# A change to a kernel

A Trainium2 kernel in raw Bass. Each change is traced through the code before it is run; then its result is given, and at the end why.

## The inputs

From the reference program:

~~~python
D_MODEL = 2048
BATCH = 1
SEQ = 512
DEPTH = 2
DEC_BATCH = 1
DEC_SEQ = 32
PAST_LEN = 512
CHUNK = 64
Q_BLOCK = 128
N_ATT_LAYERS = (DEPTH + 1) // 2
N_POOL_LAYERS = DEPTH // 2
H_A = 8
DQK = 64
DV_A = 2 * DQK
W_A = H_A * DV_A
H_B = 8
Q_LORA = 512
KV_LORA = 512
NOPE_DIM = 128
ROPE_DIM = 64
V_DIM = 128
W_B = H_B * V_DIM
ROPE_THETA = 10000.0
W_ATT = W_A + W_B
ATT_SPLITS = [W_A, 2 * W_A, 3 * W_A, 3 * W_A + Q_LORA, 3 * W_A + Q_LORA + KV_LORA,
              3 * W_A + Q_LORA + KV_LORA + ROPE_DIM]
IN_ATT = 3 * W_A + Q_LORA + KV_LORA + ROPE_DIM + W_ATT
POOL_WINDOWS = (2, 4, 8, 16)
N_POOL_GROUPS = 4
W_C = D_MODEL
POOL_GW = W_C // N_POOL_GROUPS
POOL_STATE = max(POOL_WINDOWS) - 1
EPS = 1e-6
SUBLN_EPS = 1e-5
NEG_INF = -1e30
DIFF_SCALE = DQK ** -0.5
MLA_SCALE = (NOPE_DIM + ROPE_DIM) ** -0.5
kernel_name = "chunk_causal_diffattn_mla_pool_stream_step"
~~~

The reference program's inputs, by name, type and shape:

~~~text
x_prompt: float32 [1, 512, 2048]
x_sample: float32 [1, 32, 2048]
c_prompt: float32 [1, 2048]
c_sample: float32 [1, 2048]
cache_diff_k: float32 [1, 1, 512, 8, 128]
cache_diff_v: float32 [1, 1, 512, 8, 128]
cache_mla_ckv: float32 [1, 1, 512, 512]
cache_mla_kpe: float32 [1, 1, 512, 64]
state_pool: float32 [1, 1, 15, 2048]
g_norm: float32 [2, 2048]
w_ada: float32 [2, 2048, 6144]
b_ada: float32 [2, 6144]
w_in_att: float32 [1, 2048, 6208]
w_out_att: float32 [1, 2048, 2048]
lam_q1: float32 [1, 64]
lam_k1: float32 [1, 64]
lam_q2: float32 [1, 64]
lam_k2: float32 [1, 64]
g_subln: float32 [1, 128]
g_qa: float32 [1, 512]
w_uq: float32 [1, 512, 8, 128]
w_uqr: float32 [1, 512, 8, 64]
w_uk: float32 [1, 512, 8, 128]
w_uv: float32 [1, 512, 8, 128]
g_kva: float32 [1, 512]
w_in_pool: float32 [1, 2048, 4096]
w_grp_pool: float32 [1, 4, 512, 512]
scale_pool: float32 [1, 2048]
w_out_pool: float32 [1, 2048, 2048]
g_final: float32 [2048]
~~~

## The kernel

This version passes the check below. Parts that the changes do not touch are left out, as marked.

~~~python
from contextlib import ExitStack
import math
import numpy as np
import concourse.bass as bass
from concourse import mybir
F32 = mybir.dt.float32
F32R = mybir.dt.float32r
ALU = mybir.AluOpType
ACT = mybir.ActivationFunctionType
AX = mybir.AxisListType
P = 128
D = 2048
KT = D // P
NP, NS = 512, 32
R = NP + NS
HALF = R // 2
PAST = 512
HEADS = 8
QT = NP // P
KTS = PAST // P + 1
SKEYS = PAST + NS
LORA = 512
LT = LORA // P
ZT = 32
ZQ, ZK, ZV = 8, 16, 24
GT = 16
ADA_PE = 20
ADA_P0 = 12
ADA_P1 = 48
ADA_T = 96
DQK = 64
LAM_INIT = 0.8 - 0.6 * math.exp(-0.3 * 0)
EPS, SUB_EPS = 1e-6, 1e-5
DIFF_SCALE = DQK ** -0.5
MLA_SCALE = (128 + 64) ** -0.5
MASKED = -float(2 ** 100)
WIN = (2, 4, 8, 16)
PAD = 15
PIN_BYTES = 4 * (3 * (2 * PAD + R) + R + 16)
G_KPE = ADA_PE
G_Z = G_KPE + 1
G_GATE = G_Z + ZT
G_OUT = G_GATE + GT
G_PIN = G_OUT + KT
G_GRP = G_PIN + 2 * KT
G_POUT = G_GRP + 4
G_END = G_POUT + KT
CHUNKS = ADA_PE // 4
RING = 6
def turn_of(g):
    return g // 2 - (G_KPE // 2 - 1)
class Tally:
    def __init__(self, sem):
        self.sem, self.base, self.k, self.t, self.per = sem, 0, 0, None, 0
    def loop(self, t, per):
        self.base, self.k, self.t, self.per = self.base + self.k, 0, t, per
    def end(self, count):
        assert self.k == self.per, (self.k, self.per)
        self.base, self.k, self.t, self.per = self.base + self.per * count, 0, None, 0
    def inc(self, ins):
        ins.then_inc(self.sem, 1)
        self.k += 1
        return self.base + self.k + (self.per * self.t if self.t is not None else 0)
def program(nc, xT, cT, cB, w_ada_pe, w_ada_dve, bada, gnorm, w_kpe, w_z, w_gate, w_out, w_pin, w_grp, w_pout,
# ... lines 65 to 67 left out
    g_scr = nc.dram_tensor("gate_scratch", (GT, P, R), F32, kind="Internal").ap()
    d_scr = nc.dram_tensor("pool_d_scratch", (KT, P, R), F32, kind="Internal").ap()
    pg_scr = nc.dram_tensor("pool_gate_scratch", (KT, P, R), F32, kind="Internal").ap()
    keep = ExitStack()
    with keep:
        def sb(name, shape, dt=F32, scope=keep):
            return scope.enter_context(nc.sbuf_tensor(name, shape, dt))
        def sem(name):
            return keep.enter_context(nc.semaphore(name))
        h_hi = sb("h_hi", [P, KT, R], F32R)
        h_lo = sb("h_lo", [P, KT, R], F32R)
        w_raw = sb("w_raw", [P, 2, D])
# ... lines 80 to 96 left out
        pool_last = sb("pool_last", [P, KT, 2, PAD])
# ... lines 98 to 104 left out
        PS = keep.enter_context(nc.psum_tensor("banks", [P, 8, 512], F32))
# ... lines 106 to 162 left out
        pt = sb("pt", [P, 2, QT, NP], scope=ml_loop)
# ... lines 164 to 196 left out
        rs8 = sb("rs8", [HEADS, R], scope=dif)
        sel_row = sb("sel_row", [HEADS, HEADS, P], scope=dif)
        dif.close()
        consts_in = sem("consts_in"); x_in = sem("x_in"); cond_in = sem("cond_in"); condb_in = sem("condb_in")
        raw_in = [sem(f"raw_in{s}") for s in range(2)]
        ring_in = [sem(f"ring_in{i}") for i in range(RING)]
        adr_in = [sem(f"adr_in{s}") for s in range(2)]
# ... lines 204 to 206 left out
        mm_done = sem("mm_done")
# ... lines 208 to 211 left out
        dve_step = sem("dve_step"); act_step = sem("act_step"); ada_row = sem("ada_row"); ada_turned = sem("ada_turned"); x_normed = sem("x_normed"); ones_ready = sem("ones_ready")
        staged = sem("staged"); stored = [sem(f"stored{s}") for s in range(2)]
        kpe_ready = sem("kpe_ready"); lam_ready = sem("lam_ready"); lam_exp = sem("lam_exp"); lam_sum = sem("lam_sum")
        out_done = sem("out_done")
        dv, ac = Tally(dve_step), Tally(act_step)
# ... lines 217 to 235 left out
        pg_stored = sem("pg_stored"); grp_in = sem("grp_in"); pg_in = [sem(f"pg_in{n}") for n in range(4)]; d_upper = sem("d_upper"); y_upper = sem("y_upper"); grp_mm = sem("grp_mm")
        grp_y = sem("grp_y"); d_split = sem("d_split"); y_ready = sem("y_ready"); y_fin = sem("y_fin"); pool_pre_in = sem("pool_pre_in"); pad_zero = sem("pad_zero"); pad_free = sem("pad_free"); qps_free = sem("qps_free")
        y_stored = [sem(f"y_stored{s}") for s in range(2)]
        def vchain(dve, ins):
            dve.wait_ge(dve_step, dv.inc(ins))
        def achain(act, ins):
            act.wait_ge(act_step, ac.inc(ins))
        def pairs(ap):
            return ap.rearrange("(t s) p n -> s t p n", s=2)
        def tile_of(pair, s, t):
            return pair[s, bass.ds(t, 1)].rearrange("t p n -> p (t n)")
        def at(ap, k):
            return ap[:, bass.ds(k, 1), :].rearrange("p k r -> p (k r)")
        GROUP_ROWS = ((0, slice(0, NP)), (1, slice(NP, R)))
        def scaled_x(n, t, s):
            return at(x, 4 * t + s) if n == 0 else (stage[:, 0], stage[:, 1], w2[:, 0:R], w4[:, 0:R])[s]
        d_halves = [(h_hi[:, 4 * g:4 * g + 4], h_lo[:, 4 * g:4 * g + 4]) for g in range(1, 4)] + [(d_hi3, d_lo3)]
# ... lines 253 to 255 left out
        CONSTS = 16 * 16
        block = keep.enter_context(nc.Block())
        @block.sync
        def _(sp):
            sp.dma_start(cond_t[:], cT).then_inc(cond_in, 16)
            def load_w(src, slot, ready=None):
                if ready is not None:
                    sp.wait_ge(split_ready, ready)
                sp.dma_start(w_raw[:, slot], src).then_inc(raw_in[slot], 16)
            def load_ada(pair_slot, src, used=None):
                if used is not None:
                    sp.wait_ge(adr_used, used)
                sp.dma_start(w_adr[:, pair_slot], src).then_inc(adr_in[pair_slot], 16)
            for g in range(ADA_PE):
                if g >= RING:
                    sp.wait_ge(mm_done, g - RING + 1)
                sp.dma_start(ring[g % RING], w_ada_pe[g]).then_inc(ring_in[g % RING], 16)
                if g == 0:
                    sp.dma_start(cond_b[:], cB.to_broadcast((P, 2 * D)).rearrange("p (a d) -> p a d", a=2)).then_inc(condb_in, 16)
                if g < ADA_P0:
                    load_ada(g % 2, w_ada_dve[g], g - 1 if g >= 2 else None)
                if g == 1:
                    sp.dma_start(x[:], xT).then_inc(x_in, 16)
            sp.wait_ge(mm_done, G_KPE - 1)
            load_w(w_kpe, G_KPE % 2)
# ... lines 281 to 303 left out
            def load_mla_w(t):
                for s in range(2):
                    sp.dma_start(wq[:, s].rearrange("p c d -> p (c d)"), tile_of(uq2, s, t)).then_inc(ml_w_in, 16)
                    sp.dma_start(wk[:, s].rearrange("p c d -> p (c d)"), tile_of(uk2, s, t)).then_inc(ml_w_in, 16)
                    sp.dma_start(wkT[:, s], tile_of(ukT2, s, t)).then_inc(ml_w_in, 16)
                sp.dma_start(wr[:].rearrange("p c d -> p (c d)"),
                             w_uqr[bass.ds(t, 1)].rearrange("t p n -> p (t n)")).then_inc(ml_w_in, 16)
                sp.dma_start(wv[:].rearrange("p c d -> p (c d)"),
                             w_uv2[bass.ds(t, 1)].rearrange("t p n -> p (t n)")).then_inc(ml_w_in, 16)
            def load_mla_g(t):
                for s in range(2):
                    sp.dma_start(sg[:, s], tile_of(g2, s, t + HEADS // 2)).then_inc(ml_v_in, 16)
# ... lines 316 to 334 left out
            def load_qk(t):
                for s in range(2):
                    sp.dma_start(qd[:, s], tile_of(z2, s, t + ZQ // 2)).then_inc(df_a_in, 16)
                    sp.dma_start(kd[:, s], tile_of(z2, s, t + ZK // 2)).then_inc(df_a_in, 16)
                    sp.dma_start(kcs[:, s], tile_of(kc2, s, t)).then_inc(df_a_in, 16)
            def load_v(t):
                for s in range(2):
                    sp.dma_start(vd[:, s], tile_of(z2, s, t + ZV // 2)).then_inc(df_vd_in, 16)
            def load_vc(t):
                for s in range(2):
                    sp.dma_start(vcs[:, s], vc2[s, bass.ds(t, 1)].rearrange("t p j e -> p (t j) e")).then_inc(df_v_in, 16)
# ... lines 346 to 357 left out
            load_w(w_out[2], G_OUT % 2, G_OUT + 2 - G_KPE)
            sp.wait_ge(df_fin, HEADS)
            sp.dma_start(cond_b[:], cB.to_broadcast((P, 2 * D)).rearrange("p (a d) -> p a d", a=2)).then_inc(condb_in, 16)
            for s in range(2):
                load_ada(s, w_ada_dve[ADA_P0 + ADA_P1 + s])
            sp.dma_start(x[:, 0:4], xT[:, 0:4]).then_inc(x_in, 16)
            load_w(w_out[3], (G_OUT + 1) % 2, G_OUT + 3 - G_KPE)
            sp.dma_start(x[:, 4:KT], xT[:, 4:KT]).then_inc(x_in, 16)
            with sp.Fori(0, KT // 2 - 2) as t:
                for s in range(2):
                    load_w(tile_of(wo2, s, t + 2), (G_OUT + s) % 2, 2 * t + 4 + G_OUT - G_KPE + s)
            with sp.Fori(0, KT) as t:
                for s in range(2):
                    load_w(tile_of(wp2, s, t), (G_PIN + s) % 2, 2 * t + G_PIN - G_KPE + s)
            for g in range(4):
                load_w(w_grp[g], (G_GRP + g) % 2, G_GRP - G_KPE + g)
                sp.wait_ge(d_stored, 16 * (4 * g + 4))
                if g:
                    sp.wait_ge(d_split, 4 * g)
                sp.dma_start(d_raw[:], d_scr[4 * g:4 * g + 4].rearrange("t p r -> p t r")).then_inc(grp_in, 16)
                sp.wait_ge(pg_stored, 16 * (4 * g + 4))
                for n in range(4):
                    if g:
                        sp.wait_ge(grp_y, 4 * (g - 1) + n + 1)
                    sp.dma_start(pg[:, n], pg_scr[4 * g + n]).then_inc(pg_in[n], 16)
            with sp.Fori(0, KT // 2) as t:
                for s in range(2):
                    load_w(tile_of(wy2, s, t), (G_POUT + s) % 2, 2 * t + G_POUT - G_KPE + s)
            for k in range(KT):
                sp.wait_ge(y_fin, k + 1)
                sp.dma_start(y_out[k], x[:, k]).then_inc(y_stored[k % 2], 16)
            sp.wait_ge(out_done, 16)
            for s in range(2):
                sp.wait_ge(y_stored[s], 16 * KT // 2)
        @block.gpsimd
        def _(pool):
            pool.memset(ones[:], 1.0).then_inc(ones_ready, 1)
            for dst, src in ((cos_t, cosT), (sin_t, sinT), (swap_t, swap), (id_t, ident), (sel_col, selc),
                             (bada_t, bada), (gnorm_t, gnorm), (rcount_t, rcount), (lamsel_t, lamsel), (pool_pre, poolT)):
                pool.dma_start(dst[:], src).then_inc(consts_in, 16)
            for dst, src in ((scale_v, scale_pool), (gfin_v, gfin), (gsub_v, gsub), (gqa_v, gqa), (gkva_v, gkva)):
                pool.dma_start(dst, src).then_inc(consts_in, 16)
            pool.dma_start(lam_in[:], lamv.to_broadcast((P, 4 * DQK)).rearrange("p (a d) -> p a d", a=4)).then_inc(consts_in, 16)
            pool.wait_ge(split_ready, 1)
            for k in range(KT):
# ... lines 403 to 416 left out
            def add_squares(n):
                pool.wait_ge(ssq_zero, n)
                with pool.Fori(0, KT // 2) as t:
                    for s in range(2):
                        pool.wait_ge(sq_ready, 2 * t + (KT * n + s + 1))
                        pool.tensor_tensor(ssq[:], ssq[:], stage[:, s], ALU.add).then_inc(sq_added, 1)
                        pool.wait_ge(sq_added, 2 * t + (KT * n + s + 1))
# ... lines 424 to 428 left out
        def _(pe):
            def small(out, lhsT, rhs, start, stop):
                return pe.matmul(out, lhsT, rhs, start=start, stop=stop)
            def row_sums(n):
                if n == 0:
                    pe.wait_ge(ones_ready, 1)
                pe.wait_ge(sq_added, KT * (n + 1))
                for a in range(2):
                    m = small(PS[:, (6 if n else 2) + a, 0:HALF], ones[:], ssq[:, a * HALF:(a + 1) * HALF], True, True)
                m.then_inc(var_ready, 1)
            pe.wait_ge(cond_ready, 1)
            def ada_turn(c):
                if c == 0:
                    pe.wait_ge(consts_in, CONSTS)
                pe.wait_ge(ada_row, c + 1)
                for q in range(4):
                    f = 2 * (4 * c + q)
                    m = pe.transpose(PS[:, 1, f:f + 2], stage[0:2, 1, q * P:(q + 1) * P], id_t[0:2, 0:2])
                m.then_inc(ada_turned, 1)
            for g in range(ADA_PE):
# ... lines 449 to 452 left out
                for k in range(4):
                    m = small(PS[0:2, 0, :], cond_t[:, 4 * (g % 4) + k, :], ring[g % RING][:, k * 512:(k + 1) * 512],
                              g % 4 == 0 and k == 0, g % 4 == 3 and k == 3)
                m.then_inc(mm_done, 1)
                if g % 4 == 1 and c:
                    ada_turn(c - 1)
                if g == ADA_PE - 6:
                    row_sums(0)
            def tile_products(slot, k, first, last):
                ks = slice(k * P, (k + 1) * P)
                for i, (w, h) in enumerate(((w_hi, h_hi), (w_hi, h_lo), (w_lo, h_hi))):
                    for a in range(2):
                        m = small(PS[:, 2 * slot + a, 0:HALF], w[:, slot, ks], h[:, k, a * HALF:(a + 1) * HALF],
                                  first and i == 0, last and i == 2)
                return m
            def big_tile(slot, h_wait=None):
                for k in range(KT):
                    if h_wait is not None:
                        pe.wait_ge(h_ready, h_wait + k + 3)
                    m = tile_products(slot, k, k == 0, k == KT - 1)
                m.then_inc(mm_done, 1)
            def big_wait(g, twice_t=0, t=0):
                pe.wait_ge(split_ready, twice_t + (g - G_KPE + 2))
                pe.wait_ge(acc_free[g % 2], t + turn_of(g))
            def big_loop(g0, first, end):
                with pe.Fori(first, end) as t:
                    for s in range(2):
                        big_wait(g0 + s, 2 * t, t)
                        big_tile((g0 + s) % 2)
            ada_turn(CHUNKS - 1)
            big_wait(G_KPE)
            big_tile(G_KPE % 2, 0)
            big_loop(G_Z, 0, ZT // 2)
            big_loop(G_GATE, 0, GT // 2)
            for s in range(2):
                pe.wait_ge(acc_free[s], turn_of(G_OUT + (G_OUT + s) % 2))
            pe.wait_ge(lat_step, 2 * (2 * LT - 1))
            pe.wait_ge(adr_used, ADA_P0 + ADA_P1)
# ... lines 491 to 501 left out
            with pe.Fori(0, HEADS // 2) as t:
# ... lines 503 to 530 left out
                        m = small(PS[:, 4, f:f + NS], wkT[:, s, c * P:(c + 1) * P], qn[:, s, NP:R], True, True)
                m.then_inc(ml_item, 1)
                def scores(u):
                    s, i = u // QT, u % QT
                    n, b = P * (i + 1), u % 4
                    if u >= 4:
                        pe.wait_ge(ml_exp, 8 * t + u - 3)
                    qs, e = slice(P * i, P * i + P), slice(DQK * s, DQK * s + DQK)
                    small(PS[:, b, 0:n], qn[:, s, qs], kn[:, s, 0:n], True, False)
                    small(PS[:, b, n - DQK:n], maskq_t[:], maskk_t[:], False, False)
                    small(PS[:, b, 0:n], qpe[e, qs], kpe[e, 0:n], False, True).then_inc(ml_score, 1)
                def turn(u):
                    i = u % QT
                    pe.wait_ge(ml_norm, 8 * t + u + 1)
                    if u >= 2:
                        pe.wait_ge(ml_ptev, 8 * t + u - 1)
                    for j in range(i + 1):
                        m = pe.transpose(PS[:, 4 + u % 2, j * P:(j + 1) * P], px[:, u % 3, j * P:(j + 1) * P], id_t[:])
                    m.then_inc(ml_tr, 1)
                def values(s):
                    pe.wait_ge(ml_ptev, 8 * t + 4 * s + 4)
                    for j in range(QT):
                        m = small(PS[:, 6 + s, P * j:NP], vb[:, j, s * P:(s + 1) * P], pt[:, s, j, P * j:NP],
                                  j == 0, j == QT - 1)
                    m.then_inc(ml_pv, 1)
# ... lines 556 to 572 left out
            SPLIT = HALF
# ... lines 574 to 606 left out
            with pe.Fori(0, HEADS // 2) as t:
# ... lines 608 to 616 left out
                    m.then_inc(df_vt, 1)
                pe.wait_ge(df_a_in, 96 * t + 96)
                def scores(u):
                    s, i = u // QT, u % QT
                    n = P * (i + 1)
                    if u >= 2:
                        pe.wait_ge(df_exp, 8 * t + u - 1)
                    for e in range(2):
                        b, es = 2 * (u % 2) + e, slice(DQK * e, DQK * e + DQK)
                        small(PS[:, b, 0:n], qd[es, s, P * i:P * i + P], kd[es, s, 0:n], True, False)
                        m = small(PS[:, b, n - DQK:n], maskq_t[:], maskk_t[:], False, True)
                    m.then_inc(df_score, 1)
                def turn(u):
                    i = u % QT
                    pe.wait_ge(df_norm, 8 * t + u + 1)
                    if u >= 2:
                        pe.wait_ge(df_ptev, 8 * t + u - 1)
                    for j in range(i + 1):
                        m = pe.transpose(PS[:, 4 + u % 2, j * P:(j + 1) * P], pxd[:, u % 3, 0, j * P:(j + 1) * P], id_t[:])
                    m.then_inc(df_tr, 1)
                def values(s):
                    if s == 0:
                        pe.wait_ge(df_vrev, 2 * t + 2)
                    pe.wait_ge(df_ptev, 8 * t + 4 * s + 4)
                    for j in range(QT):
                        m = small(PS[:, 6 + s, P * j:NP], vr[:, s, j, :], ptd[:, s, j, P * j:NP], j == 0, j == QT - 1)
                    m.then_inc(df_pv, 1)
                def sample_scores():
                    for s in range(2):
                        for e in range(2):
                            r, es = 32 * (2 * s + e), slice(DQK * e, DQK * e + DQK)
                            q = qd[es, s, NP:R]
                            small(PS[r:r + 32, 0, 0:HALF], q, kcs[es, s, 0:HALF], True, True)
                            small(PS[r:r + 32, 1, 0:PAST - HALF], q, kcs[es, s, HALF:PAST], True, True)
                            m = small(PS[r:r + 32, 1, PAST - HALF:HALF], q, kd[es, s, NP:R], True, True)
                    m.then_inc(dfs_score, 1)
# ... lines 653 to 739 left out
        def parts(ap_rows):
            return ((0, slice(0, HALF), slice(0, HALF), 0), (1, slice(0, NP - HALF), slice(HALF, NP), 0),
                    (1, slice(NP - HALF, HALF), slice(NP, R), 1))
        @block.scalar
        def _(act):
# ... lines 745 to 748 left out
            def square(k, dst):
                act.activation(dst, at(x, k), ACT.Square).then_inc(sq_ready, 1)
            def root(n):
                act.activation(act_tmp[0:1, n + 2:n + 3], ones[0:1, 0:1], ACT.Sqrt)
                act.wait_ge(var_eps, n + 1)
                act.activation(rstd[:], rstd[:], ACT.Sqrt).then_inc(std_ready, 1)
# ... lines 755 to 771 left out
            def affine(n):
                with act.Fori(0, KT // 4) as t:
                    for s in range(4):
                        act.wait_ge(xn_ready, 4 * t + (KT * n + s + 1))
                        for c, r in GROUP_ROWS:
                            ins = act.activation(at(h_hi, 4 * t + s)[:, r], scaled_x(n, t, s)[:, r], ACT.Identity,
                                                 bias=mod[:, c, bass.ds(4 * t + (3 * KT * n + s), 1)])
                        ins.then_inc(hf_ready, 1)
# ... lines 780 to 784 left out
            def load_ada(t, s, a):
                act.wait_ge(adr_used, 2 * t + (a + 1))
                act.dma_start(w_adr[:, a % 2], tile_of(wd2, s, t + (a // 2 + 1))).then_inc(adr_in[a % 2], 16)
            def store_loop(g0, first, end, func, out2, base, ada=None):
                with act.Fori(first, end) as t:
                    for s in range(2):
                        if ada is not None:
                            load_ada(t, s, ada + s)
                        slot = (g0 + s) % 2
                        act.wait_ge(mm_done, 2 * t + (g0 + s + 1))
                        act.activation(rows(stage[:, s]), acc[slot], func).then_inc(acc_free[slot], 1)
                        act.wait_ge(acc_free[slot], t + turn_of(g0 + s + 2))
                        act.dma_start(tile_of(out2, s, t), stage[:, s]).then_inc(stored[s], 16)
                    for s in range(2):
                        act.wait_ge(stored[s], 16 * t + (base + 16))
# ... lines 800 to 810 left out
            with act.Fori(0, HEADS // 2) as t:
# ... lines 812 to 815 left out
                act.wait_ge(ml_item, 6 * t + 5)
                act.activation(vb[:].rearrange("p (a j) e -> p a (j e)", a=2), PS[:, 2:4, :], ACT.Copy).then_inc(ml_ev_a, 1)
                for u in range(8):
                    n = P * (u % QT + 1)
                    if u >= 3:
                        act.wait_ge(ml_tr, 8 * t + u - 2)
                    act.wait_ge(ml_max, 8 * t + u + 1)
# ... lines 823 to 834 left out
            with act.Fori(0, HEADS // 2) as t:
                for s in range(2):
                    act.wait_ge(df_vt, 2 * t + s + 1)
                    act.activation(vr[:, s, 0:QT, :].rearrange("p j e -> p (j e)"), PS[:, 6, :], ACT.Copy)
                    act.activation(vr[0:NS, s, QT, :], PS[0:NS, 7, 0:P], ACT.Copy).then_inc(df_vrev, 1)
                for u in range(8):
                    n, slot = P * (u % QT + 1), u % 3
                    if u >= 3:
                        act.wait_ge(df_tr, 8 * t + u - 2)
                    act.wait_ge(df_max, 8 * t + u + 1)
# ... lines 845 to 865 left out
            act.activation(rs8[:], rs8[:], ACT.Sqrt).then_inc(df_std, 1)
            act.wait_ge(condb_in, 32)
            act.activation(cond_b[:], cond_b[:], ACT.Silu).then_inc(condb_ready, 1)
            def gated(t, g0, n, gate_tile, ada=None):
                for s in range(2):
                    if ada is not None:
                        load_ada(t, s, ada + s)
                    slot = (g0 + s) % 2
                    act.wait_ge(mm_done, 2 * t + (g0 + s + 1))
                    act.wait_ge(sq_added, 2 * t + (KT * n + s - 1))
                    for bank, cols, r, c in parts(R):
                        ins = act.activation(stage[:, s, r], PS[:, 2 * slot + bank, cols], ACT.Identity,
                                             scale=mod[:, c, bass.ds(2 * t + (gate_tile + s), 1)])
                    ins.then_inc(acc_free[slot], 1)
                    act.wait_ge(x_new, 2 * t + (KT * (n - 1) + s + 1))
                    square(2 * t + s, stage[:, s])
# ... lines 882 to 885 left out
            root(1)
            affine(1)
            act.wait_ge(pad_zero, 1)
            with act.Fori(0, KT) as t:
                us, gs = G_PIN % 2, (G_PIN + 1) % 2
                act.activation(u_ext[:, PAD + NP:2 * PAD + NP], at(pool_pre, t), ACT.Copy)
                act.wait_ge(mm_done, 2 * t + (G_PIN + 1))
                for bank, cols, r, c in parts(R):
                    off = PAD + r.start + PAD * c
# ... lines 895 to 897 left out
                act.dma_start(d_scr[bass.ds(t, 1)].rearrange("t p r -> p (t r)"), d_st[:]).then_inc(d_stored, 16)
                act.wait_ge(mm_done, 2 * t + (G_PIN + 2))
                act.activation(rows(stage[:, 1]), acc[gs], ACT.Silu).then_inc(acc_free[gs], 1)
                act.wait_ge(acc_free[gs], t + turn_of(G_PIN + 3))
                act.dma_start(pg_scr[bass.ds(t, 1)].rearrange("t p r -> p (t r)"), stage[:, 1]).then_inc(pg_stored, 16)
                act.wait_ge(pg_stored, 16 * t + 16)
            act.dma_start(pool_out, pool_last[:]).then_inc(out_done, 16)
            act.wait_ge(mm_done, G_GRP)
            def upper_d(g):
                act.wait_ge(grp_in, 16 * g + 16)
                for k in range(4):
                    act.activation(d_halves[g][0][:, k], d_raw[:, k], ACT.Copy).then_inc(d_upper, 1)
            upper_d(0)
            for q in range(KT):
                act.wait_ge(grp_y, q + 1)
                act.activation(h_hi[:, q], stage[:, q % 2], ACT.Copy).then_inc(y_upper, 1)
                if q % 4 == 0 and q < KT - 4:
# ... lines 915 to 919 left out
        def _(dve):
            dve.memset(ssq[:], 0.0).then_inc(split_ready, 1)
            dve.wait_ge(split_ready, 1)
            def row_scale(n):
                dve.wait_ge(var_ready, n + 1)
                sums = PS[:, 6:8, 0:HALF] if n else PS[:, 2:4, 0:HALF]
                dve.tensor_scalar(rows(rstd[:]), sums, 1.0 / D, EPS, ALU.mult, ALU.add).then_inc(var_eps, 1)
                if n < 2:
                    dve.memset(ssq[:], 0.0).then_inc(ssq_zero, 1)
                    dve.wait_ge(ssq_zero, n + 1)
                dve.wait_ge(std_ready, n + 1)
                vchain(dve, dve.reciprocal(rstd[:], rstd[:]))
            def add_bias(a, b):
                for c in range(2):
                    ins = dve.tensor_tensor(mod[:, c, a:b], mod[:, c, a:b], bada_t[:, a:b], ALU.add)
                vchain(dve, ins)
            def fold_scale(n):
                a = (3 * n + 1) * KT
                for c in range(2):
                    ins = dve.scalar_tensor_tensor(out=aff[:, c, :], in0=mod[:, c, a:a + KT], scalar=1.0,
                                                   in1=gnorm_t[:, n, :], op0=ALU.add, op1=ALU.mult)
                vchain(dve, ins)
            def split(g, t2=0, t=0):
                slot = g % 2
                dve.wait_ge(raw_in[slot], 16 * t + 16 * (g // 2 + 1 - ADA_PE // 2))
                dve.wait_ge(mm_done, t2 + (g - 1))
                vchain(dve, dve.tensor_copy(w_hi[:, slot], w_raw[:, slot]))
                dve.tensor_tensor(w_lo[:, slot], w_raw[:, slot], w_hi[:, slot].bitcast(F32),
                                  ALU.subtract).then_inc(split_ready, 1)
            def make_h(n):
                with dve.Fori(0, KT // 4) as t:
                    dve.wait_ge(h_ready, 4 * t + (KT * n + 2))
                    def scaled(s):
                        for c, r in GROUP_ROWS:
                            src, dst, scale = at(x, 4 * t + s)[:, r], scaled_x(n, t, s)[:, r], aff[:, c, bass.ds(4 * t + s, 1)]
                            if n == 0:
                                ins = dve.tensor_scalar(dst, src, scale, None, ALU.mult)
                            else:
                                ins = dve.scalar_tensor_tensor(out=dst, in0=src, scalar=scale, in1=rstd[:, r],
                                                               op0=ALU.mult, op1=ALU.mult)
                        ins.then_inc(xn_ready, 1)
                    def lower(s):
                        dve.wait_ge(hf_ready, 4 * t + (KT * n + s + 1))
                        for c, r in GROUP_ROWS:
                            ins = dve.scalar_tensor_tensor(out=at(h_lo, 4 * t + s)[:, r], in0=scaled_x(n, t, s)[:, r],
                                                           scalar=mod[:, c, bass.ds(4 * t + (3 * KT * n + s), 1)],
                                                           in1=at(h_hi, 4 * t + s)[:, r].bitcast(F32),
                                                           op0=ALU.add, op1=ALU.subtract)
                        ins.then_inc(h_ready, 1)
# ... lines 969 to 974 left out
                dve.wait_ge(h_ready, KT * (n + 1) + 2)
            def ada_tile(a, t2, t):
                slot = a % 2
                dve.wait_ge(adr_in[slot], 16 * t + 16 * (a // 2 + 1))
                for c in range(2):
                    ins = dve.tensor_tensor_reduce(ada_junk, w_adr[:, slot], cond_b[:, c, :], 1.0, 0.0, ALU.mult, ALU.add,
                                                   ada_acc[:, c:c + 1])
                    if c == 0:
                        vchain(dve, ins)
                ins.then_inc(adr_used, 1)
                dve.wait_ge(adr_used, t2 + a + 1)
                vchain(dve, dve.tensor_copy(mod[:, :, bass.ds(t2 + (ADA_PE + a), 1)].rearrange("p c k -> p (c k)"),
                                            ada_acc[:]))
            dve.memset(maskq_t[:, 0:DQK], 1.0)
            dve.memset(maskq_t[:, DQK:P], 0.0)
            dve.memset(maskk_t[:], MASKED).then_inc(masks_ready, 1)
            dve.wait_ge(condb_ready, 1)
            with dve.Fori(0, ADA_P0 // 2) as t:
                dv.loop(t, 4)
                for s in range(2):
                    ada_tile(s, 2 * t, t)
            dv.end(ADA_P0 // 2)
            row_scale(0)
            for k in range(KT):
                dve.tensor_tensor(x[:, k], x[:, k], rstd[:], ALU.mult).then_inc(x_normed, 1)
            dve.wait_ge(x_normed, KT)
            dve.wait_ge(consts_in, CONSTS)
            add_bias(ADA_PE, ADA_PE + ADA_P0)
            split(G_KPE)
            dve.wait_ge(ada_turned, CHUNKS)
            turned = PS[:, 1, 0:2 * ADA_PE].rearrange("p (t c) -> p c t", c=2)
            for c in range(2):
# ... lines 1007 to 1057 left out
            def halves_of_h(src, hi, lo, done):
                vchain(dve, dve.tensor_copy(hi, src))
                dve.tensor_tensor(lo, src, hi.bitcast(F32), ALU.subtract).then_inc(done, 1)
# ... lines 1061 to 1063 left out
            with dve.Fori(0, HEADS // 2) as t:
# ... lines 1065 to 1079 left out
                    e = slice(DQK * s, DQK * s + DQK)
                    dve.tensor_copy(qps[e, bass.ds(2 * t + s, 1), :].rearrange("p h r -> p (h r)"), qpe[e, NP:R])
                def maxima(u):
                    n = P * (u % QT + 1)
                    dve.wait_ge(ml_score, 8 * t + u + 1)
                    vchain(dve, dve.tensor_reduce(st[:, 0, u:u + 1], PS[:, u % 4, 0:n], AX.X, ALU.max))
                    dve.tensor_scalar(st[:, 1, u:u + 1], st[:, 0, u:u + 1], -MLA_SCALE, None, ALU.mult).then_inc(ml_max, 1)
                def normalise(u):
                    n = P * (u % QT + 1)
                    dve.wait_ge(ml_exp, 8 * t + u + 1)
                    vchain(dve, dve.reciprocal(st[:, 3, u:u + 1], st[:, 2, u:u + 1]))
                    dve.tensor_scalar(px[:, u % 3, 0:n], px[:, u % 3, 0:n], st[:, 3, u:u + 1], None,
                                      ALU.mult).then_inc(ml_norm, 1)
                def turned_out(u):
                    i = u % QT
                    dve.wait_ge(ml_tr, 8 * t + u + 1)
                    dve.tensor_copy(pt[:, u // QT, 0:i + 1, P * i:P * i + P],
                                    PS[:, 4 + u % 2, 0:P * (i + 1)].rearrange("p (j q) -> p j q", q=P)).then_inc(ml_ptev, 1)
                def finish(s):
                    dve.wait_ge(ml_pv, 2 * t + s + 1)
                    dve.wait_ge(ml_v_in, 32 * t + 32)
                    if s:
                        dve.wait_ge(ml_fin, 2 * t + 2)
                    vchain(dve, dve.tensor_tensor(fo[:], PS[:, 6 + s, :], sg[:, s, 0:NP], ALU.mult))
                    hi, lo = (at(h, 2 * t + (HEADS + s))[:, 0:NP] for h in (h_hi, h_lo))
                    halves_of_h(fo[:], hi, lo, ml_fin)
# ... lines 1106 to 1133 left out
            with dve.Fori(0, HEADS // 2) as t:
                dv.loop(t, 8 * 5 + 4)
                def maxima(u):
                    n, b = P * (u % QT + 1), 2 * (u % 2)
                    dve.wait_ge(df_score, 8 * t + u + 1)
                    vchain(dve, dve.tensor_reduce(std[:, u, 0:2], PS[:, b:b + 2, 0:n], AX.X, ALU.max))
                    dve.tensor_scalar(std[:, u, 2:4], std[:, u, 0:2], -DIFF_SCALE, None, ALU.mult).then_inc(df_max, 1)
                def combine(u):
                    n, slot = P * (u % QT + 1), u % 3
                    dve.wait_ge(df_exp, 8 * t + u + 1)
                    vchain(dve, dve.reciprocal(std[:, u, 6:8], std[:, u, 4:6]))
                    vchain(dve, dve.tensor_scalar(std[:, u, 0:1], std[:, u, 7:8], neg_lam, None, ALU.mult))
                    vchain(dve, dve.tensor_scalar(pxd[:, slot, 1, 0:n], pxd[:, slot, 1, 0:n], std[:, u, 0:1], None, ALU.mult))
                    vchain(dve, dve.scalar_tensor_tensor(out=pxd[:, slot, 0, 0:n], in0=pxd[:, slot, 0, 0:n],
                                                         scalar=std[:, u, 6:7], in1=pxd[:, slot, 1, 0:n],
                                                         op0=ALU.mult, op1=ALU.add))
                    dve.memset(lam_in[:, 0, 0:1], 0.0).then_inc(df_norm, 1)
                def turned_out(u):
                    s, i = u // QT, u % QT
                    dve.wait_ge(df_tr, 8 * t + u + 1)
                    dve.tensor_copy(ptd[:, s, 0:i + 1, P * i:P * i + P],
                                    PS[:, 4 + u % 2, 0:P * (i + 1)].rearrange("p (j q) -> p j q", q=P)).then_inc(df_ptev, 1)
# ... lines 1156 to 1188 left out
            for h in range(HEADS):
# ... lines 1190 to 1194 left out
                halves_of_h(od[:, h], h_hi[:, h], h_lo[:, h], df_fin)
            def update(g, t2, t, n, k, slot):
                dve.wait_ge(acc_free[g % 2], t + turn_of(g + 2))
                dve.tensor_tensor(at(x, t2 + k), at(x, t2 + k), stage[:, slot], ALU.add).then_inc(x_new, 1)
            with dve.Fori(0, KT // 2) as t:
                dv.loop(t, 6)
                for s in range(2):
                    split(G_OUT + s + 1, 2 * t, t)
                    dve.wait_ge(condb_ready, 2)
                    dve.wait_ge(x_in, 48)
                    ada_tile(ADA_P0 + ADA_P1 + s, 2 * t, t)
                    update(G_OUT + s, 2 * t, t, 1, s, s)
            dv.end(KT // 2)
            add_bias(ADA_PE + ADA_P0 + ADA_P1, ADA_T)
            dve.memset(lam_in[:, 0, 0:1], 0.0).then_inc(pad_free, 1)
            fold_scale(1)
# ... lines 1211 to 1214 left out
            for grp, w in enumerate(WIN):
                with dve.Fori(4 * grp, 4 * grp + 4) as t:
# ... lines 1217 to 1219 left out
                    split(G_PIN + 1, dve_t2, t)
                    dve.wait_ge(acc_free[us], t + turn_of(G_PIN + 2))
                    width = 2 * PAD + R
                    src = u_ext
# ... lines 1224 to 1241 left out
            def lower_d(g):
                for k in range(4):
                    dve.wait_ge(d_upper, 4 * g + k + 1)
                    dve.tensor_tensor(d_halves[g][1][:, k], d_raw[:, k], d_halves[g][0][:, k].bitcast(F32),
                                      ALU.subtract).then_inc(d_split, 1)
            def group_out(q):
                n = q % 4
                if q < KT:
                    dve.wait_ge(pg_in[n], 16 * (q // 4 + 1))
                    dve.wait_ge(grp_mm, q + 1)
                    if q >= 2:
                        dve.wait_ge(y_ready, q - 1)
                    dve.scalar_tensor_tensor(out=rows(stage[:, q % 2]), in0=PS[:, 2 * n:2 * n + 2, 0:HALF],
                                             scalar=scale_v[:, q:q + 1], in1=rows(pg[:, n]),
                                             op0=ALU.mult, op1=ALU.mult).then_inc(grp_y, 1)
                if q:
                    dve.wait_ge(y_upper, q)
                    dve.tensor_tensor(h_lo[:, q - 1], stage[:, (q - 1) % 2], h_hi[:, q - 1].bitcast(F32),
                                      ALU.subtract).then_inc(y_ready, 1)
            dve.wait_ge(mm_done, G_GRP)
            lower_d(0)
            for g in range(4):
                split(G_GRP + g + 1)
                group_out(4 * g)
                if g < 3:
                    lower_d(g + 1)
                for n in range(1, 4):
                    group_out(4 * g + n)
                dve.memset(lam_in[:, 0, 0:1], 0.0).then_inc(acc_free[(G_GRP + g) % 2], 1)
            group_out(KT)
            with dve.Fori(0, KT // 2 - 1) as t:
# ... lines 1273 to 1284 left out
def tables():
# ... lines 1286 to 1289 left out
    cos, sin = np.tile(np.cos(ang), (4, 1)), np.tile(np.sin(ang), (4, 1))
# ... lines 1291 to 1307 left out
    def tiles(w):
        k, n = w.shape
        return np.ascontiguousarray(w.reshape(k // P, P, n // P, P).transpose(2, 1, 0, 3)).reshape(n // P, P, k)
    def vec(v):
        return np.ascontiguousarray(v.reshape(-1, P).T)
    def featT(a):
        return np.ascontiguousarray(a.T.reshape(-1, P, a.shape[0]).transpose(1, 0, 2))
# ... lines 1315 to 1337 left out
        "w_pout": tiles(f["w_out_pool"][0]),
# ... lines 1339 to 1354 left out
_ARGS = ("xT cT cB w_ada_pe w_ada_dve bada gnorm w_kpe w_z w_gate w_out w_pin w_grp w_pout lamv gsub gqa gkva w_uq w_uqr "
         "w_ukT w_uv w_uk w_uv2 scale_pool gfin kc vc ckvT ckv kpeT poolT cosT sinT swap ident rcount lamsel selc selr").split()
_OUTS = (("y", (KT, P, R)), ("z", (ZT, P, R)), ("ckv_new", (LT, P, R)), ("kpe_new", (DQK, R)), ("pool_new", (P, KT, 2, PAD)))
def kernel(**inputs):
# ... lines 1359 to 1363 left out
    for name in _ARGS:
        a = np.ascontiguousarray(laid[name])
        arrays[f"in_{name}"] = a
        args.append(nc.dram_tensor(f"in_{name}", a.shape, mybir.dt.from_np(a.dtype), kind="ExternalInput").ap())
    for name, shape in _OUTS:
        args.append(nc.dram_tensor(f"out_{name}", shape, F32, kind="ExternalOutput").ap())
# ... lines 1370 to 1377 left out
    C = np.ascontiguousarray
# ... lines 1379 to 1384 left out
~~~

## The check

Each version is built for the chip and then run in the instruction-level simulator with its race detector on. The run must end, and the outputs must be finite and agree with the reference within bounds. A version can fail by a data race, a semaphore race, a deadlock, NaN or inf, wrong values, a read of memory that it has not written, or a refusal by the build. The simulator fills memory that was never written with NaN and refuses most reads of bytes that still belong to an earlier tile.

## Change 1, to the kernel above

~~~diff
--- before.py
+++ after.py
@@ -24,8 +24,8 @@
 ZT = 32
 ZQ, ZK, ZV = 8, 16, 24
 GT = 16
-ADA_PE = 20
-ADA_P0 = 12
+ADA_PE = 16
+ADA_P0 = 16
 ADA_P1 = 48
 ADA_T = 96
 DQK = 64
@@ -46,6 +46,7 @@
 G_POUT = G_GRP + 4
 G_END = G_POUT + KT
 CHUNKS = ADA_PE // 4
+NORM_AT = 6
 RING = 6
 def turn_of(g):
     return g // 2 - (G_KPE // 2 - 1)
@@ -197,7 +198,7 @@
         rs8 = sb("rs8", [HEADS, R], scope=dif)
         sel_row = sb("sel_row", [HEADS, HEADS, P], scope=dif)
         dif.close()
-        consts_in = sem("consts_in"); x_in = sem("x_in"); cond_in = sem("cond_in"); condb_in = sem("condb_in")
+        consts_in = sem("consts_in"); x_in = sem("x_in"); x_rest_in = sem("x_rest_in"); cond_in = sem("cond_in"); condb_in = sem("condb_in")
         raw_in = [sem(f"raw_in{s}") for s in range(2)]
         ring_in = [sem(f"ring_in{i}") for i in range(RING)]
         adr_in = [sem(f"adr_in{s}") for s in range(2)]
@@ -246,6 +247,8 @@
             return pair[s, bass.ds(t, 1)].rearrange("t p n -> p (t n)")
         def at(ap, k):
             return ap[:, bass.ds(k, 1), :].rearrange("p k r -> p (k r)")
+        def unit(u):
+            return (0, u) if u < QT else (1, 2 * QT - 1 - u)
         GROUP_ROWS = ((0, slice(0, NP)), (1, slice(NP, R)))
         def scaled_x(n, t, s):
             return at(x, 4 * t + s) if n == 0 else (stage[:, 0], stage[:, 1], w2[:, 0:R], w4[:, 0:R])[s]
@@ -358,29 +361,31 @@
             load_w(w_out[2], G_OUT % 2, G_OUT + 2 - G_KPE)
             sp.wait_ge(df_fin, HEADS)
             sp.dma_start(cond_b[:], cB.to_broadcast((P, 2 * D)).rearrange("p (a d) -> p a d", a=2)).then_inc(condb_in, 16)
+            sp.dma_start(x[:, 0:4], xT[:, 0:4]).then_inc(x_in, 16)
             for s in range(2):
                 load_ada(s, w_ada_dve[ADA_P0 + ADA_P1 + s])
-            sp.dma_start(x[:, 0:4], xT[:, 0:4]).then_inc(x_in, 16)
             load_w(w_out[3], (G_OUT + 1) % 2, G_OUT + 3 - G_KPE)
-            sp.dma_start(x[:, 4:KT], xT[:, 4:KT]).then_inc(x_in, 16)
+            sp.dma_start(x[:, 4:KT], xT[:, 4:KT]).then_inc(x_rest_in, 16)
             with sp.Fori(0, KT // 2 - 2) as t:
                 for s in range(2):
                     load_w(tile_of(wo2, s, t + 2), (G_OUT + s) % 2, 2 * t + 4 + G_OUT - G_KPE + s)
             with sp.Fori(0, KT) as t:
                 for s in range(2):
                     load_w(tile_of(wp2, s, t), (G_PIN + s) % 2, 2 * t + G_PIN - G_KPE + s)
+            for g in range(2):
+                load_w(w_grp[g], (G_GRP + g) % 2, G_GRP - G_KPE + g)
             for g in range(4):
-                load_w(w_grp[g], (G_GRP + g) % 2, G_GRP - G_KPE + g)
                 sp.wait_ge(d_stored, 16 * (4 * g + 4))
                 if g:
                     sp.wait_ge(d_split, 4 * g)
                 sp.dma_start(d_raw[:], d_scr[4 * g:4 * g + 4].rearrange("t p r -> p t r")).then_inc(grp_in, 16)
+                load_w(w_grp[g + 2] if g < 2 else w_pout[g - 2], (G_GRP + g) % 2, G_GRP + 2 - G_KPE + g)
                 sp.wait_ge(pg_stored, 16 * (4 * g + 4))
                 for n in range(4):
                     if g:
                         sp.wait_ge(grp_y, 4 * (g - 1) + n + 1)
                     sp.dma_start(pg[:, n], pg_scr[4 * g + n]).then_inc(pg_in[n], 16)
-            with sp.Fori(0, KT // 2) as t:
+            with sp.Fori(1, KT // 2) as t:
                 for s in range(2):
                     load_w(tile_of(wy2, s, t), (G_POUT + s) % 2, 2 * t + G_POUT - G_KPE + s)
             for k in range(KT):
@@ -456,7 +461,7 @@
                 m.then_inc(mm_done, 1)
                 if g % 4 == 1 and c:
                     ada_turn(c - 1)
-                if g == ADA_PE - 6:
+                if g == ADA_PE - 3:
                     row_sums(0)
             def tile_products(slot, k, first, last):
                 ks = slice(k * P, (k + 1) * P)
@@ -531,7 +536,7 @@
                         m = small(PS[:, 4, f:f + NS], wkT[:, s, c * P:(c + 1) * P], qn[:, s, NP:R], True, True)
                 m.then_inc(ml_item, 1)
                 def scores(u):
-                    s, i = u // QT, u % QT
+                    s, i = unit(u)
                     n, b = P * (i + 1), u % 4
                     if u >= 4:
                         pe.wait_ge(ml_exp, 8 * t + u - 3)
@@ -540,7 +545,7 @@
                     small(PS[:, b, n - DQK:n], maskq_t[:], maskk_t[:], False, False)
                     small(PS[:, b, 0:n], qpe[e, qs], kpe[e, 0:n], False, True).then_inc(ml_score, 1)
                 def turn(u):
-                    i = u % QT
+                    i = unit(u)[1]
                     pe.wait_ge(ml_norm, 8 * t + u + 1)
                     if u >= 2:
                         pe.wait_ge(ml_ptev, 8 * t + u - 1)
@@ -617,7 +622,7 @@
                     m.then_inc(df_vt, 1)
                 pe.wait_ge(df_a_in, 96 * t + 96)
                 def scores(u):
-                    s, i = u // QT, u % QT
+                    s, i = unit(u)
                     n = P * (i + 1)
                     if u >= 2:
                         pe.wait_ge(df_exp, 8 * t + u - 1)
@@ -627,7 +632,7 @@
                         m = small(PS[:, b, n - DQK:n], maskq_t[:], maskk_t[:], False, True)
                     m.then_inc(df_score, 1)
                 def turn(u):
-                    i = u % QT
+                    i = unit(u)[1]
                     pe.wait_ge(df_norm, 8 * t + u + 1)
                     if u >= 2:
                         pe.wait_ge(df_ptev, 8 * t + u - 1)
@@ -816,7 +821,7 @@
                 act.wait_ge(ml_item, 6 * t + 5)
                 act.activation(vb[:].rearrange("p (a j) e -> p a (j e)", a=2), PS[:, 2:4, :], ACT.Copy).then_inc(ml_ev_a, 1)
                 for u in range(8):
-                    n = P * (u % QT + 1)
+                    n = P * (unit(u)[1] + 1)
                     if u >= 3:
                         act.wait_ge(ml_tr, 8 * t + u - 2)
                     act.wait_ge(ml_max, 8 * t + u + 1)
@@ -838,7 +843,7 @@
                     act.activation(vr[:, s, 0:QT, :].rearrange("p j e -> p (j e)"), PS[:, 6, :], ACT.Copy)
                     act.activation(vr[0:NS, s, QT, :], PS[0:NS, 7, 0:P], ACT.Copy).then_inc(df_vrev, 1)
                 for u in range(8):
-                    n, slot = P * (u % QT + 1), u % 3
+                    n, slot = P * (unit(u)[1] + 1), u % 3
                     if u >= 3:
                         act.wait_ge(df_tr, 8 * t + u - 2)
                     act.wait_ge(df_max, 8 * t + u + 1)
@@ -886,7 +891,7 @@
             root(1)
             affine(1)
             act.wait_ge(pad_zero, 1)
-            with act.Fori(0, KT) as t:
+            def u_and_gate(t, last):
                 us, gs = G_PIN % 2, (G_PIN + 1) % 2
                 act.activation(u_ext[:, PAD + NP:2 * PAD + NP], at(pool_pre, t), ACT.Copy)
                 act.wait_ge(mm_done, 2 * t + (G_PIN + 1))
@@ -900,14 +905,19 @@
                 act.activation(rows(stage[:, 1]), acc[gs], ACT.Silu).then_inc(acc_free[gs], 1)
                 act.wait_ge(acc_free[gs], t + turn_of(G_PIN + 3))
                 act.dma_start(pg_scr[bass.ds(t, 1)].rearrange("t p r -> p (t r)"), stage[:, 1]).then_inc(pg_stored, 16)
-                act.wait_ge(pg_stored, 16 * t + 16)
-            act.dma_start(pool_out, pool_last[:]).then_inc(out_done, 16)
+                if not last:
+                    act.wait_ge(pg_stored, 16 * t + 16)
+            with act.Fori(0, KT - 1) as t:
+                u_and_gate(t, False)
+            with act.Fori(KT - 1, KT) as t:
+                u_and_gate(t, True)
             act.wait_ge(mm_done, G_GRP)
             def upper_d(g):
                 act.wait_ge(grp_in, 16 * g + 16)
                 for k in range(4):
                     act.activation(d_halves[g][0][:, k], d_raw[:, k], ACT.Copy).then_inc(d_upper, 1)
             upper_d(0)
+            act.dma_start(pool_out, pool_last[:]).then_inc(out_done, 16)
             for q in range(KT):
                 act.wait_ge(grp_y, q + 1)
                 act.activation(h_hi[:, q], stage[:, q % 2], ACT.Copy).then_inc(y_upper, 1)
@@ -989,17 +999,21 @@
             dve.memset(maskq_t[:, DQK:P], 0.0)
             dve.memset(maskk_t[:], MASKED).then_inc(masks_ready, 1)
             dve.wait_ge(condb_ready, 1)
-            with dve.Fori(0, ADA_P0 // 2) as t:
-                dv.loop(t, 4)
-                for s in range(2):
-                    ada_tile(s, 2 * t, t)
-            dv.end(ADA_P0 // 2)
+            def p0_ada(first, end):
+                with dve.Fori(first, end) as t:
+                    dv.loop(t - first, 4)
+                    for s in range(2):
+                        ada_tile(s, 2 * t, t)
+                dv.end(end - first)
+            p0_ada(0, NORM_AT)
             row_scale(0)
             for k in range(KT):
                 dve.tensor_tensor(x[:, k], x[:, k], rstd[:], ALU.mult).then_inc(x_normed, 1)
             dve.wait_ge(x_normed, KT)
+            p0_ada(NORM_AT, ADA_P0 // 2)
             dve.wait_ge(consts_in, CONSTS)
             add_bias(ADA_PE, ADA_PE + ADA_P0)
+            dve.wait_ge(mm_done, ADA_PE)
             split(G_KPE)
             dve.wait_ge(ada_turned, CHUNKS)
             turned = PS[:, 1, 0:2 * ADA_PE].rearrange("p (t c) -> p c t", c=2)
@@ -1080,20 +1094,20 @@
                     e = slice(DQK * s, DQK * s + DQK)
                     dve.tensor_copy(qps[e, bass.ds(2 * t + s, 1), :].rearrange("p h r -> p (h r)"), qpe[e, NP:R])
                 def maxima(u):
-                    n = P * (u % QT + 1)
+                    n = P * (unit(u)[1] + 1)
                     dve.wait_ge(ml_score, 8 * t + u + 1)
                     vchain(dve, dve.tensor_reduce(st[:, 0, u:u + 1], PS[:, u % 4, 0:n], AX.X, ALU.max))
                     dve.tensor_scalar(st[:, 1, u:u + 1], st[:, 0, u:u + 1], -MLA_SCALE, None, ALU.mult).then_inc(ml_max, 1)
                 def normalise(u):
-                    n = P * (u % QT + 1)
+                    n = P * (unit(u)[1] + 1)
                     dve.wait_ge(ml_exp, 8 * t + u + 1)
                     vchain(dve, dve.reciprocal(st[:, 3, u:u + 1], st[:, 2, u:u + 1]))
                     dve.tensor_scalar(px[:, u % 3, 0:n], px[:, u % 3, 0:n], st[:, 3, u:u + 1], None,
                                       ALU.mult).then_inc(ml_norm, 1)
                 def turned_out(u):
-                    i = u % QT
+                    i = unit(u)[1]
                     dve.wait_ge(ml_tr, 8 * t + u + 1)
-                    dve.tensor_copy(pt[:, u // QT, 0:i + 1, P * i:P * i + P],
+                    dve.tensor_copy(pt[:, unit(u)[0], 0:i + 1, P * i:P * i + P],
                                     PS[:, 4 + u % 2, 0:P * (i + 1)].rearrange("p (j q) -> p j q", q=P)).then_inc(ml_ptev, 1)
                 def finish(s):
                     dve.wait_ge(ml_pv, 2 * t + s + 1)
@@ -1134,12 +1148,12 @@
             with dve.Fori(0, HEADS // 2) as t:
                 dv.loop(t, 8 * 5 + 4)
                 def maxima(u):
-                    n, b = P * (u % QT + 1), 2 * (u % 2)
+                    n, b = P * (unit(u)[1] + 1), 2 * (u % 2)
                     dve.wait_ge(df_score, 8 * t + u + 1)
                     vchain(dve, dve.tensor_reduce(std[:, u, 0:2], PS[:, b:b + 2, 0:n], AX.X, ALU.max))
                     dve.tensor_scalar(std[:, u, 2:4], std[:, u, 0:2], -DIFF_SCALE, None, ALU.mult).then_inc(df_max, 1)
                 def combine(u):
-                    n, slot = P * (u % QT + 1), u % 3
+                    n, slot = P * (unit(u)[1] + 1), u % 3
                     dve.wait_ge(df_exp, 8 * t + u + 1)
                     vchain(dve, dve.reciprocal(std[:, u, 6:8], std[:, u, 4:6]))
                     vchain(dve, dve.tensor_scalar(std[:, u, 0:1], std[:, u, 7:8], neg_lam, None, ALU.mult))
@@ -1149,7 +1163,7 @@
                                                          op0=ALU.mult, op1=ALU.add))
                     dve.memset(lam_in[:, 0, 0:1], 0.0).then_inc(df_norm, 1)
                 def turned_out(u):
-                    s, i = u // QT, u % QT
+                    s, i = unit(u)
                     dve.wait_ge(df_tr, 8 * t + u + 1)
                     dve.tensor_copy(ptd[:, s, 0:i + 1, P * i:P * i + P],
                                     PS[:, 4 + u % 2, 0:P * (i + 1)].rearrange("p (j q) -> p j q", q=P)).then_inc(df_ptev, 1)
@@ -1196,15 +1210,28 @@
             def update(g, t2, t, n, k, slot):
                 dve.wait_ge(acc_free[g % 2], t + turn_of(g + 2))
                 dve.tensor_tensor(at(x, t2 + k), at(x, t2 + k), stage[:, slot], ALU.add).then_inc(x_new, 1)
-            with dve.Fori(0, KT // 2) as t:
-                dv.loop(t, 6)
-                for s in range(2):
-                    split(G_OUT + s + 1, 2 * t, t)
-                    dve.wait_ge(condb_ready, 2)
-                    dve.wait_ge(x_in, 48)
+            split(G_OUT + 1)
+            split(G_OUT + 2)
+            dve.wait_ge(condb_ready, 2)
+            dve.wait_ge(x_in, 32)
+            for s in range(2):
+                if s:
+                    split(G_OUT + 3)
+                ada_tile(ADA_P0 + ADA_P1 + s, 0, 0)
+                update(G_OUT + s, 0, 0, 1, s, s)
+            dve.wait_ge(x_rest_in, 16)
+            with dve.Fori(1, KT // 2 - 1) as t:
+                dv.loop(t - 1, 6)
+                for s in range(2):
                     ada_tile(ADA_P0 + ADA_P1 + s, 2 * t, t)
                     update(G_OUT + s, 2 * t, t, 1, s, s)
-            dv.end(KT // 2)
+                    split(G_OUT + s + 2, 2 * t, t)
+            dv.end(KT // 2 - 2)
+            for k in range(KT - 2, KT):
+                ada_tile(ADA_P0 + ADA_P1 + k, 0, 0)
+                update(G_OUT + k, 0, 0, 1, k, k % 2)
+                if k == KT - 2:
+                    split(G_PIN)
             add_bias(ADA_PE + ADA_P0 + ADA_P1, ADA_T)
             dve.memset(lam_in[:, 0, 0:1], 0.0).then_inc(pad_free, 1)
             fold_scale(1)
@@ -1260,6 +1287,7 @@
                                       ALU.subtract).then_inc(y_ready, 1)
             dve.wait_ge(mm_done, G_GRP)
             lower_d(0)
+            dve.wait_ge(pg_stored, 16 * KT)
             for g in range(4):
                 split(G_GRP + g + 1)
                 group_out(4 * g)
~~~

### Trace

1. The diff, in order.
 - Constants: `ADA_PE` 20 to 16, `ADA_P0` 12 to 16, new `NORM_AT = 6`.
 - New semaphore `x_rest_in`; new helper `unit(u)`.
 - sync: the `x[:, 0:4]` reload goes ahead of two ada loads, the rest of x signals `x_rest_in`; `w_grp`/`w_pout` loads are issued earlier.
 - PE: `row_sums(0)` at g = 13; `unit` in both attention loops on PE, ACT and DVE.
 - ACT: the pool loop is split, its last `pg_stored` wait dropped, the `pool_out` DMA moved.
 - DVE: the ada phase is split round `row_scale(0)`, with a new `mm_done` wait; the out-projection loop is peeled; `pg_stored` is waited for before the groups.

2. Constants. G_KPE = 16, G_Z = 17, G_GATE = 49, G_OUT = 65, G_PIN = 81, G_GRP = 113, G_POUT = 117. All shift by 4, so every slot parity stays. `turn_of(16)` = 8 - 7 = 1, as it was for 20. ADA_PE + ADA_P0 = 32 both times; + 48 = 80, leaving 16 tiles for the out loop. Tiles 64 and 65 keep `adr` slots 0 and 1.

3. Startup: can the ada loads and the norm wait on each other? sync at g waits `mm_done >= g-5`, issues ring g, then `load_ada` waits `adr_used >= g-1`. DVE runs tiles 0 to 11, then `row_scale(0)` waits `var_ready`. With `adr_used` = 12, sync passes g = 13 (needs 12), issues ring 14, and stops at `load_ada(14)` (needs 13). PE needs rings up to 13 before `row_sums(0)`; ring 13 is out. At g = 13, c = 3, `ada_turn(2)` needs `ada_row` 3, which rests on chunk 2 (g = 8 to 11). So the sums are reached before ring 15 is needed.

4. The other leg is ACT: `root(0)` must come before ACT waits for chunk 3 (`mm_done` 16), and after row 2. The order of rows and `root(0)` is in the omitted ACT lines, so it is not settled here. After it, DVE normalises x and runs tiles 12 to 15; tile 12 waits `adr_in[0]` at 16*6 + 16 = 112, the seventh load into slot 0. `dv.loop(t - first, 4)` restarts at zero and `dv.end(2)` closes it. The tallies agree.

5. Does the last ring tile collide with weight buffers? g = 15 uses `ring[3]`; g = 19 used `ring[1]`. The ring declaration is omitted. Six slots of [P, 2048] match two slots each of `w_raw`, `w_hi`, `w_lo`, so aliasing is plausible. `split(16)` alone waits only `mm_done` 15, but the new `dve.wait_ge(mm_done, ADA_PE)` holds it for all 16. The `w_kpe` load waits 15 and writes `w_raw` slot 0; that is a conflict only if `ring[3]` is that slot, which no printed line shows.

6. PSUM at startup: `row_sums(0)` writes banks 2 and 3, ada products bank 0, transposes bank 1. `big_tile(0)` writes banks 0 and 1 and waits `acc_free[0] >= 1`, while `turned` reads bank 1. The increment is omitted; its value is unchanged.

7. `unit`: u = 0..3 give (0,0..3); u = 4..7 give (1,3), (1,2), (1,1), (1,0). `scores`, `turn`, `maxima`, the normalise steps, `turned_out` and the printed ACT widths all take it. For u = 4, n = 512 everywhere. Bank `u % 4` and slot `u % 3` still go by u; `ml_exp >= 8t + u - 3` still frees that bank. `values(0)` needs `ml_ptev` 8t+4, exactly head 0; `values(1)` needs 8t+8, all of head 1 in whichever order. For j it reads `pt[:, 1, j, 128j:512]`, and i >= j wrote those blocks. Nothing stale is read.

8. x reload: initial `x_in` 16, then 32 for `x[:, 0:4]`; DVE waits 32 and touches k = 0, 1. `x_rest_in` 16 precedes the loop, whose first k is 2. The second DMA is issued after `w_out[3]`, which waits `split_ready` for `split(66)`; that now precedes the x waits, so no cycle.

9. Out loop. `split(66)` needs `mm_done` 65. `split(67)` needs 66, tile 65 done, which does not need an update. Its raw load waits only on `split(65)` and comes ahead of the `df_fin` wait. s = 0: ada 64, update k = 0. s = 1: `split(68)`, needing tile 66; ada 65; update k = 1. Trip t = 1: ada 66, update(67), `split(69)` with raw count 16 + 16*(33+1-8) = 16*27; directly 69//2+1-8 = 27. t = 6: splits 79, 80. Tail: k = 14 waits `adr_in[0]` 16*40, updates, then `split(81)` = G_PIN; k = 15 finishes. Each trip has 2*(2+1) = 6 tallies. ACT's `load_ada` for tile 66 waits `adr_used` 65, from ada 64, ahead of the update waiting on ACT. Closed.

10. Group loads. The load of tile g' waits for `split(g'-2)`. sync g = 0 needs `split(113)`, from the pool phase; g = 1 needs `split(114)`, first in DVE iteration 0, after `d_raw(1)` is issued. DVE iteration 0 needs `pg` of g = 0, already issued. g = 2 needs `split(115)` in iteration 1, with `pg` of g = 1 issued; g = 3 needs `split(116)` in iteration 2, whose `pg` was issued at g = 2. `lower_d(3)` needs `d_raw(3)`, issued before that wait. `w_pout[0]`, `[1]` are tiles 117, 118 at parities 1, 0; the `Fori` from 1 resumes at 119. No cycle.

11. Dropped `pg_stored` wait: the last store reads `stage[:, 1]`. The next writer is `group_out(1)`, behind `dve.wait_ge(pg_stored, 16 * KT)`. Store 15 completed before store 16 was issued, so 256 means every store landed. sync's waits also cover DRAM. `pool_out` only moves later, and sync still waits `out_done`.

12. No printed line shows a fault. The riskiest access is the DVE write to `stage[:, 1]` under the last gate store, closed by the 256 wait. What remains is ACT's omitted startup order (a deadlock if `root(0)` comes after the last row) and the ring layout. The choice of g = 13 and of 12 tiles before the norm fits an order that works, so the forecast is a pass.

Verdict before the run: it passes the check (chance of passing: 76 in 100).

### Result

The version passed the check.

## Why change 1 passed

A near version failed with a data race:

~~~text
RaceCondition: Single-core race (core 0)
READ(w_raw) without proper synchronization with prior op WRITE(w_raw) that updates raw_in0 to 560, but this READ only waited on raw_in0 >= 544. The prior op is SDMA packets on HWDGE queue of SP (qSPDynamicHW) engines 0,1,2,3,4,5,6,7,8,9,10,11,12,13,14,15 (#207 on engine 0).
Prior Instruction I-402 :  SP DMACopy out=[dt.float32@w_raw_set:[[4096, 128], [1, 2048]], R64[SP_bcreg0_lo:SP_bcreg0_hi]] in=[dt.float32@in_w_pin_set:R[SP_tmp_400][[2048, 128], [1, 2048]], R64[SP_bcreg0_lo:SP_bcreg0_hi]] queue=qSPDynamicHW mode=Copy oob_is_err=True cce_op=AluOpType.bypass single_packet=False ant_dge_precooked=True  update:S[raw_in0]+=16
[cut]
~~~

From that version to this one:

~~~diff
--- before.py
+++ after.py
@@ -1221,5 +1221,5 @@
                 update(G_OUT + s, 0, 0, 1, s, s)
             dve.wait_ge(x_rest_in, 16)
-            with dve.Fori(1, KT // 2) as t:
+            with dve.Fori(1, KT // 2 - 1) as t:
                 dv.loop(t - 1, 6)
                 for s in range(2):
@@ -1227,5 +1227,10 @@
                     update(G_OUT + s, 2 * t, t, 1, s, s)
                     split(G_OUT + s + 2, 2 * t, t)
-            dv.end(KT // 2 - 1)
+            dv.end(KT // 2 - 2)
+            for k in range(KT - 2, KT):
+                ada_tile(ADA_P0 + ADA_P1 + k, 0, 0)
+                update(G_OUT + k, 0, 0, 1, k, k % 2)
+                if k == KT - 2:
+                    split(G_PIN)
             add_bias(ADA_PE + ADA_P0 + ADA_P1, ADA_T)
             dve.memset(lam_in[:, 0, 0:1], 0.0).then_inc(pad_free, 1)
~~~

The easiest place to break is the count of splits where the out-projection loop meets the pool loop. `split(G_OUT + s + 2, 2 * t, t)` runs two tiles ahead. Trips 1 to 6 split tiles 69 to 80, and the peeled tail adds only `split(G_PIN)`, tile 81. Tile 82 is left to the pool loop's `split(G_PIN + 1, dve_t2, t)`.

The near version ran trip 7 too, splitting 81 and 82, and the pool loop then split 82 again. From the code, `split_ready` reaches g - 14 after the split of tile g, and the load of tile g waits for g - 16, so tile 84 waits for 68. The first split of 82 gave 68, so sync could load 84 into `w_raw` slot 0 before the repeated split had read it.

The message fits: tile 82 waits for 16 * (41 + 1 - 8) = 544, tile 84 raises `raw_in0` to 560, and I-402 loads from `in_w_pin`. The reader is cut from the message, so the second split of 82 is the likely one. The rule comes from the code: a raw slot is released by a count, so each tile must be split exactly once. `if k == KT - 2:` keeps it so. The pass covers the simulator only; a chip was not run.

The trace in hindsight. The forecast was right. Step 9 decided it, with "t = 6: splits 79, 80" followed by `split(81)`; recounted, those hold, as do 16 * 27, 16 * 40 and six tallies a trip. It did not go on to say that the pool loop's first split is tile 82, so the danger shown by the near version was passed over, and step 12 named another access as the riskiest.

Step 4's order of `root(0)`, step 5's ring layout and step 9's `load_ada` count rested on left-out lines. The pass shows no deadlock or race there in the simulator, without showing those lines.

To carry over. When a loop that works ahead of its consumer is peeled or shifted, list the items split in its last trips and in the next loop's first trip. Each must appear once, because a repeat raises the count that frees the load buffer.
